# A change to a kernel

A Trainium2 kernel in raw Bass. Each change is traced through the code before it is run; then its result is given, and at the end why.

## The inputs

From the reference program:

~~~python
D_MODEL = 1024
BATCH = 1
SEQ = 256
DEPTH = 2
N_META = 16
D_CONV = 512
CONV_A_WIDTH = 3
DN_HEADS = 4
DN_HEAD_DIM = 128
DN_DIM = DN_HEADS * DN_HEAD_DIM
DN_CONV_WIDTH = 4
DN_CHUNK = 64
D_MIX = D_CONV + DN_DIM
IN_DIM = 3 * D_CONV + 4 * DN_DIM + 2 * DN_HEADS
SWA_HEADS = 16
SWA_KV_HEADS = 4
SWA_HEAD_DIM = 64
SWA_WINDOW = 128
SWA_BLOCK = 128
D_FF = 2816
FFN_CONV_WIDTH = 3
EPS = 1e-6
N_EVEN = (DEPTH + 1) // 2
N_ODD = DEPTH // 2
N_HEADS = 16
HEAD_DIM = D_MODEL // N_HEADS
D_FF_2 = 4 * D_MODEL
N_MIXERS = 2
N_A_LAYERS = (DEPTH + 1) // 2
N_B_LAYERS = DEPTH // 2
NUM_BUCKETS = 32
MAX_DISTANCE = 128
MOBA_BLOCK = 256
MOBA_TOPK = 3
MOBA_Q_CHUNK = 64
DSA_Q_LORA = 256
DSA_KV_LORA = 256
IDX_HEADS = 8
IDX_DIM = 64
DSA_TOPK_MAX = 256
DSA_Q_CHUNK = 128
DSA_IN_DIM = DSA_Q_LORA + DSA_KV_LORA + IDX_DIM + IDX_HEADS
NEG = -1e30
_drawn_inputs = setup_inputs
def setup_inputs(seed=0):
    out = dict(first_inputs(seed))
    for name, value in second_inputs(seed + 1).items():
        if name != "x":
            out[name + "_2"] = value
    return out
def setup_inputs(seed=0):
    import zlib
    import numpy as np
    out = dict(_drawn_inputs(seed))
    spreads = {}
    factors = {'swa_q_norm_w': 5.555,
     'swa_k_norm_w': 5.458,
     'swa_sinks': 8.0,
     'dsa_g_q_2': 3.002,
     'dsa_g_kv_2': 4.969}
    for name, (base, spread) in spreads.items():
        noise = np.random.default_rng([zlib.crc32(name.encode()), seed]).standard_normal(out[name].shape)
        drawn = base * np.exp(spread * noise) if base else spread * noise
        out[name] = __import__('jax').numpy.asarray(drawn.astype(out[name].dtype))
    for name, factor in factors.items():
        out[name] = (out[name] * factor).astype(out[name].dtype)
    return out
~~~

## The kernel

This version passes the check below. Parts that the changes do not touch are left out, as marked.

~~~python
from contextlib import ExitStack
import numpy as np
import concourse.bass as bass
from concourse import mybir
F32 = mybir.dt.float32
F32R = mybir.dt.float32r
ALU = mybir.AluOpType
ACT = mybir.ActivationFunctionType
AX_X = mybir.AxisListType.X
P = 128
D = 1024
KD = D // P
META = 16
SEQ = 256
T = META + SEQ
# ... lines 16 to 18 left out
EPS = 1e-6
NEG = -1e30
GONE = -3e38
TOPK = 64
HEADS = 16
HD = 64
BUCKETS = 32
CH = ((0, META), (META, P), (META + P, P))
# ... lines 27 to 38 left out
RING = 4
BANKS = 4
AHEAD = 3
# ... lines 42 to 62 left out
        self.piece0, self.tile0 = piece0, tile0
# ... lines 64 to 72 left out
LIN, NPIECES = plan()
WIDTHS = [lin.width for lin in LIN.values() for _ in range(lin.pieces)]
IN_UP = 3
def build(nc, x_t, weights, params_d, consts_d, rel_scratch, out_t):
    ctx = ExitStack()
    with ctx:
        sems = {}
        def S(name):
            if name not in sems:
                sems[name] = ctx.enter_context(nc.semaphore(name))
            return sems[name]
# ... lines 84 to 104 left out
        y_hi = sb("y_hi", [P, KD, T], F32R)
        y_lo = sb("y_lo", [P, KD, T], F32R)
# ... lines 107 to 112 left out
        eps = sb("eps", [P, 1])
        gb = sb("gb", [P, 2, IN_UP + T])
        cb = sb("cb", [P, 2, T])
        sg = sb("sg", [P, 2, T])
        vr = sb("vr", [P, 2, T])
        av = sb("av", [P, 2, T])
        small = sb("small", [P, 64])
# ... lines 120 to 135 left out
        def C(name, n=P):
            a, w = CONST_AT[name]
            return cst[0:n, a:a + w]
        def prm_col(name, j=0, n=P):
            a = PARAM_AT[name][0] + j
            return prm[0:n, a:a + 1] if isinstance(a, int) else prm[0:n, bass.ds(a, 1)]
        bank = [ctx.enter_context(nc.psum_tensor(f"bank{i}", [P, 512], F32)) for i in range(8)]
        ident = C("ident")
# ... lines 144 to 148 left out
        evac_done = S("evac_done")
        x_hi_ready, x_lo_ready = S("x_hi_ready"), S("x_lo_ready")
        y_hi_ready, y_lo_ready = S("y_hi_ready"), S("y_lo_ready")
# ... lines 152 to 161 left out
        Y0 = {"mix_out": 0, "swa_out": 8, "moba_out": 16, "dsa_q": 24, "dsa_out": 28}
# ... lines 163 to 196 left out
        def act_round(act, g, i=0, step=RING):
            if g >= END_PIECE:
                return
            slot, turn = at_piece(g, i, step)
            act.wait_ge(landed[slot], 16 * (g // RING + 1) + i * (16 * step // RING))
            if g >= RING:
                act.wait_ge(piece_used, g - RING + 1 + i * step)
            nc.scalar.activation(w_hi[:, slot, 0:WIDTHS[g]], raw[:, slot, 0:WIDTHS[g]],
                                 ACT.Copy).then_inc(hi_ready, 1)
        def dve_rest(dve, g, i=0, step=RING):
            if g >= END_PIECE:
                return
            slot, _ = at_piece(g, i, step)
            dve.wait_ge(hi_ready, g + 1 + i * step)
            nc.vector.tensor_tensor(w_lo[:, slot, 0:WIDTHS[g]], raw[:, slot, 0:WIDTHS[g]],
                                    w_hi[:, slot, 0:WIDTHS[g]].bitcast(F32),
                                    ALU.subtract).then_inc(lo_ready, 1)
        def wait_tile(eng, lin, t, i=0, step=0):
# ... lines 215 to 226 left out
        def pe_tile(pe, lin, t, i=0, step=0, ready=None, part=None):
            a, n = cols(lin.name, t)
            out = tile_bank(lin, t)[:, 0:n]
            part = part or (0, lin.chunks)
            if part[0] == 0 and lin.tile0 + t >= BANKS:
                behind = 2 if lin in (LIN["swa_in"], LIN["moba_in"]) else BANKS
                pe.wait_ge(evac_done, lin.tile0 + t - behind + 1 + i * step)
            for q in range(lin.per_tile):
                g = lin.piece0 + t // lin.per_piece * lin.per_tile + q
                slot = g % RING
                pe.wait_ge(lo_ready, g + 1 + i * (step * lin.per_tile // lin.per_piece))
                k = lin.chunks // lin.per_tile
                for c in range(max(0, part[0] - q * k), min(k, part[1] - q * k)):
                    w0 = (t % lin.per_piece * k + c) * P
                    whi, wlo = w_hi[:, slot, w0:w0 + P], w_lo[:, slot, w0:w0 + P]
                    chunk = q * k + c
                    if ready is not None:
                        ready(chunk)
                    xh, xl = inputs(lin.name, chunk, t)
                    end = chunk == lin.chunks - 1
                    nc.tensor.matmul(out, whi, xh, start=(chunk == 0), stop=False)
                    nc.tensor.matmul(out, whi, xl, start=False, stop=False)
                    mm = nc.tensor.matmul(out, wlo, xh, start=False, stop=end)
                if t % lin.per_piece == lin.per_piece - 1 and part[0] < (q + 1) * k <= part[1]:
                    mm.then_inc(piece_used, 1)
                elif lin.per_piece > 1 and t % lin.per_piece < lin.per_piece - 1:
                    mm.then_inc(S("part_done"), 1)
        def norm_sum(pe, name):
# ... lines 255 to 257 left out
            nc.tensor.matmul(bank[4][:, 0:n], C("ones"), acc[:, a:a + n], start=True,
                             stop=True).then_inc(ms_done, 1)
        def pe_linear(pe, name, tiles=None):
            lin = LIN[name]
            tiles = tiles or lin.tiles
            def ready(c):
                if name in NORMS:
                    pe.wait_ge(x_lo_ready, 8 * NORMS[name] + c + 1)
                elif name in A0:
                    pe.wait_ge(a_lo_ready, A0[name] + c + 1)
                elif name == "dsa_k":
# ... lines 269 to 275 stand in the diff
            for t in range(begun, min(4, tiles)):
                pe_tile(pe, lin, t, ready=ready if t == 0 else None)
                if name == "mix_in" and t == 2:
                    pe.wait_ge(S("ones_loaded"), 16)
                    norm_sum(pe, name)
                if name == "mix_in" and t == 3:
                    pe.wait_ge(loaded, 16)
                    nc.tensor.matmul(bank[7][0:HEADS, 0:VLEN],
                                     prm[0:BUCKETS, PARAM_AT["rel"][0]:PARAM_AT["rel"][0] + HEADS],
                                     C("onehot", BUCKETS), start=True, stop=True).then_inc(S("rel_done"), 1)
# ... lines 286 to 288 left out
            if lin.per_piece == 1 and rounds > 0:
                with pe.Fori(0, rounds) as i:
                    for t in range(4):
                        pe_tile(pe, lin, 4 + t, i, 4)
# ... lines 293 to 295 left out
            for t in rest:
                pe_tile(pe, lin, t)
        def act_std(act, name):
# ... lines 299 to 301 left out
            nc.scalar.activation(std[:, 0:n], bank[4][:, 0:n], ACT.Sqrt, bias=eps[:, 0:1],
                                 scale=1.0 / D).then_inc(std_done, 1)
        def dve_rstd(dve, name):
# ... lines 305 to 307 left out
            nc.vector.reciprocal(rstd[:, 0:n], std[:, 0:n]).then_inc(rstd_done, 1)
# ... lines 309 to 312 left out
        def act_x_hi(act, name, c):
            nc.scalar.activation(x_hi[:, c, :], h[:, c, :], ACT.Copy,
                                 scale=norm_w(name, c)).then_inc(x_hi_ready, 1)
        def dve_x_lo(dve, name, c):
            dve.wait_ge(x_hi_ready, 8 * NORMS[name] + c + 1)
            nc.vector.scalar_tensor_tensor(out=x_lo[:, c, :], in0=h[:, c, :], scalar=norm_w(name, c),
                                           in1=x_hi[:, c, :].bitcast(F32), op0=ALU.mult,
                                           op1=ALU.subtract).then_inc(x_lo_ready, 1)
        pool_count = [0]
        def pool_link(pool, ins):
            pool_count[0] += 1
            ins.then_inc(pool_own, 1)
            pool.wait_ge(pool_own, pool_count[0])
        def pool_squares(pool, c):
            if c == 0:
                ins = nc.gpsimd.tensor_tensor(acc[:], h[:, c, :], h[:, c, :], ALU.mult)
            else:
                pool_link(pool, nc.gpsimd.tensor_tensor(sq[:], h[:, c, :], h[:, c, :], ALU.mult))
                ins = nc.gpsimd.tensor_tensor(acc[:], acc[:], sq[:], ALU.add)
            if c == KD - 1:
                ins.then_inc(acc_done, 1)
# ... lines 334 to 336 left out
        def dve_link(dve, ins):
            dve_count[0] += 1
            ins.then_inc(dve_own, 1)
            dve.wait_ge(dve_own, dve_count[0])
        def act_link(act, ins):
            act_count[0] += 1
            ins.then_inc(act_own, 1)
            act.wait_ge(act_own, act_count[0])
        def dve_resid(dve, name):
# ... lines 346 to 348 left out
            for t in range(lin.tiles):
# ... lines 350 to 354 left out
                nc.vector.tensor_tensor(h[:, t, a:a + n], tile_bank(lin, t)[:, 0:n], h[:, t, a:a + n],
                                        ALU.add).then_inc(evac_done, 1)
# ... lines 357 to 364 left out
        def act_resid(act, name):
            lin = LIN[name]
            for t in range(lin.tiles):
# ... lines 368 to 370 left out
                act.wait_ge(evac_done, lin.tile0 + t + 1)
# ... lines 372 to 393 left out
        def dve_gated(dve, name):
# ... lines 395 to 403 left out
            def low(j, i):
                dve.wait_ge(a_hi_ready, a0 + j + 1 + 2 * i)
                nc.vector.tensor_tensor(a_lo[:, j + 2 * i, c0:], av[:, j % 2, c0:],
                                        a_hi[:, j + 2 * i, c0:].bitcast(F32),
                                        ALU.subtract).then_inc(a_lo_ready, 1)
            def slot_a(j, i):
# ... lines 410 to 416 left out
                nc.vector.tensor_tensor(gb[:, j % 2, IN_UP + g0:], tile_bank(lin, 2 * j)[:, 0:n], rstd[:, g0:],
                                        ALU.mult).then_inc(evac_done, 1)
            def slot_b(j, i):
# ... lines 420 to 422 left out
                nc.vector.scalar_tensor_tensor(out=cb[:, j % 2, c0:], in0=g[:, IN_UP - 1 + c0:IN_UP - 1 + T],
                                               scalar=conv_w(name, 1, j + 2 * i), in1=cb[:, j % 2, c0:],
                                               op0=ALU.mult, op1=ALU.add).then_inc(S("tap2_done"), 1)
                wait_tile(dve, lin, 2 * j + 1, i, 4)
                nc.vector.tensor_tensor(vr[:, j % 2, c0:], tile_bank(lin, 2 * j + 1)[:, 0:T - c0], rstd[:, c0:],
                                        ALU.mult).then_inc(evac_done, 1)
                dve.wait_ge(S("tap2_done"), p0 + j + 1 + 2 * i)
                nc.vector.scalar_tensor_tensor(out=cb[:, j % 2, c0:], in0=g[:, IN_UP - 2 + c0:IN_UP - 2 + T],
                                               scalar=conv_w(name, 0, j + 2 * i), in1=cb[:, j % 2, c0:],
                                               op0=ALU.mult, op1=ALU.add).then_inc(S("conv_done"), 1)
# ... lines 433 to 437 left out
        def act_gated(act, name):
# ... lines 439 to 442 left out
            def high(j, i):
                act.wait_ge(a_ready, p0 + j + 1 + 2 * i)
                nc.scalar.activation(a_hi[:, j + 2 * i, c0:], av[:, j % 2, c0:],
                                     ACT.Copy).then_inc(a_hi_ready, 1)
# ... lines 447 to 452 left out
            def slot_b(j, i):
                act_round(act, lin.piece0 + 2 * j + 1 + AHEAD, i, 4)
                act.wait_ge(evac_done, lin.tile0 + 2 * j + 1 + 4 * i)
                nc.scalar.activation(cb[:, j % 2, c0:], gb[:, j % 2, IN_UP + c0:], ACT.Copy,
                                     scale=conv_w(name, 2, j + 2 * i)).then_inc(S("tap_done"), 1)
# ... lines 458 to 477 left out
        oT = place(where[y_hi.name] + 4 * T, "oT", [P, 4, T])[0]
        pb, _ = place(u_at + 12 * T + 3 * 4 * T, "pb", [P, 2, 512])
        state, _ = place(squares_at + 3 * 3 * 512, "state", [P, 2, 4, P])
        xm, _ = place(u_at + 8 * T, "xm", [P, 2, 512])
        xt, _ = place(u_at + 12 * T + 2 * 4 * T, "xt", [P, 2, 512])
        rr, at = place(where[y_lo.name] + 4 * T, "rr", [P, 512])
        vn, _ = place(at, "vn", [P, 512])
# ... lines 485 to 497 left out
                    slot(t, i)
        def dn_w(tap, f):
            return prm_col("dn_conv", tap * QKV + f)
        INV_BANKS = {1: (bank[0][:, :], bank[5][:, :], bank[6][:, :]),
                     2: (bank[1][:, :], bank[7][:, :], bank[2][:, :]),
                     0: tuple(bank[4][:, 4 * META * i:4 * META * (i + 1)] for i in range(3))}
        BC = (bank[0], bank[1], bank[2], bank[7])
        ROWS = [(x, n) for x in (8, 4) for n in range(3)]
# ... lines 506 to 511 stand in the diff
        p_ready = [S(f"p_ready{n}") for n in range(3)]
        y_done = [S(f"y_done{n}") for n in range(3)]
        xt_ready = [S(f"xt_ready{n}") for n in range(3)]
        def by_head(ap):
            return ap.rearrange("p (h c) -> p h c", h=4)
        def yt_bank(n):
            return INV_BANKS[n][2][:, 0:4 * CH[n][1]]
        def half(ap, level, odd):
            return ap.rearrange("p (g x b) -> p g x b", x=2, b=1 << (level - 1))[:, :, odd, :]
        def odd_of(n, level):
            c = CH[n][1]
# ... lines 523 to 528 left out
        def dve_mix(dve, name):
            lin = LIN[name]
            def conv(t, i, *between):
                g = gb[:, t % 2, :]
                dve.wait_ge(S("mix_tap3"), t + 1 + 4 * i)
                taps = ((2, S("mix_tap2")), (1, S("mix_tap1")), (0, S("mix_conv")))
                for (tap, done), other in zip(taps, between):
                    nc.vector.scalar_tensor_tensor(
                        out=cb[:, t % 2, :], in0=g[:, tap:tap + T], scalar=dn_w(tap, t + 4 * i),
                        in1=cb[:, t % 2, :], op0=ALU.mult, op1=ALU.add).then_inc(done, 1)
# ... lines 539 to 541 left out
            def slot(t, i):
                def read_out():
                    wait_tile(dve, lin, t, i, 4)
                    nc.vector.tensor_tensor(gb[:, t % 2, IN_UP:], tile_bank(lin, t)[:, 0:T], rstd[:],
                                            ALU.mult).then_inc(evac_done, 1)
# ... lines 547 to 554 left out
            def plain(t, dst, n=P):
                wait_tile(dve, lin, t)
                nc.vector.tensor_tensor(dst, tile_bank(lin, t)[0:n, 0:T], rstd[0:n, :],
                                        ALU.mult).then_inc(evac_done, 1)
            def side(k):
                t = SIDE0 + k
                j, part = (k - 4) // 3, (k - 4) % 3
                if k < 4:
                    plain(t, zs[:, k, :])
                else:
                    plain(t, (vr[:, 0, :], vr[:, 1, :], sg[:, 0, :])[part])
                dve_rest(dve, lin.piece0 + t + AHEAD)
                if k < 4:
                    return
                if part == 1 and j:
                    y_low(dve, "mix_out", j - 1, av[:, (j - 1) % 2, :])
                if part == 2:
                    dve.wait_ge(S("glu_tap"), j + 1)
                    g = gb[:, j % 2, :]
                    for tap in (1, 0):
                        dve_link(dve, nc.vector.scalar_tensor_tensor(
                            out=cb[:, j % 2, :], in0=g[:, 1 + tap:1 + tap + T],
                            scalar=prm_col("conv_a", tap * 4 + j), in1=cb[:, j % 2, :],
                            op0=ALU.mult, op1=ALU.add))
                    dve.wait_ge(evac_done, lin.tile0 + t + 1)
                    nc.vector.tensor_tensor(av[:, j % 2, :], cb[:, j % 2, :], sg[:, 0, :],
                                            ALU.mult).then_inc(S("y_ready"), 1)
                if k == SIDES - 1:
                    y_low(dve, "mix_out", 3, av[:, 1, :])
            mix_slots(dve, slot)
            dve.wait_ge(S("rel_done"), 1)
            nc.vector.tensor_tensor(relv[:], bank[7][0:HEADS, 0:VLEN], C("future", HEADS),
                                    ALU.add).then_inc(S("rel_ready"), 1)
# ... lines 588 to 598 left out
            for t0, c in CH:
                nc.vector.tensor_tensor_scan(ba[0:4, t0:t0 + c], C("ones", 4)[:, 0:1].to_broadcast([4, c]),
                                             g3[0:4, t0:t0 + c], 0.0, ALU.mult,
                                             ALU.add).then_inc(S("rows_ready"), 1)
            dve_link(dve, nc.vector.tensor_scalar(g1[32:36, :], g1[32:36, :], 1.0, None, ALU.add))
            nc.vector.reciprocal(ba[32:36, :], g1[32:36, :]).then_inc(S("rows_ready"), 1)
# ... lines 605 to 613 left out
            nc.vector.reciprocal(l2r[0:8, :], l2s[:]).then_inc(S("l2_ready"), 1)
# ... lines 615 to 624 left out
            for n, (t0, c) in enumerate(CH):
                for hd in range(4):
                    ins = nc.vector.tensor_scalar(dm[0:c, n, hd * c:(hd + 1) * c], decb[0:c, hd, t0:t0 + c],
                                                  colsb[0:c, n, hd:hd + 1], 0.0, ALU.subtract, ALU.min)
                ins.then_inc(S("diff_ready"), 1)
                nc.vector.tensor_copy(dlast[:, n, :], decb[:, :, t0 + c - 1]).then_inc(S("dlast_ready"), 1)
            dve.wait_ge(S("dlast_ready"), 3)
            nc.vector.tensor_tensor(kdc[:], dlast[:], colsb[:, :, 0:4], ALU.subtract).then_inc(
# ... lines 633 to 637 left out
            for n, (t0, c) in enumerate(CH):
# ... lines 639 to 648 left out
                dve_link(dve, nc.vector.tensor_tensor(qk_t[0:c, n, 0:w], bank[5 + n][0:c, 0:w],
                                                      dm[0:c, n, 0:w], ALU.mult))
                q3 = qk_t[0:c, n, 0:w].rearrange("p (h c) -> p h c", h=4)
                nc.vector.tensor_tensor(q3, q3, C("incl", c)[:, 0:c].unsqueeze(1).to_broadcast([c, 4, c]),
                                        ALU.mult).then_inc(S("qk_t_ready"), 1)
            side(7)
            for level, n in INVERSE:
                t0, c = CH[n]
                w = 4 * c
                if n == 1 and 2 <= level <= 6:
                    side(7 + level)
                if level == 1:
                    dve.wait_ge(bt_ready[n], 1)
                    nc.vector.tensor_tensor(by_head(xt_of(n)[0:c, 0:w]),
                                            ident[0:c, 0:c].unsqueeze(1).to_broadcast([c, 4, c]),
                                            by_head(bt[0:c, n, 0:w]), ALU.subtract).then_inc(xt_ready[n], 1)
                    if n == 0:
                        side(8)
                    continue
                dve.wait_ge(y_done[n], level - 1)
                if level < LEVELS[n]:
                    x = half(xm_of(n)[0:c, 0:w], level, 0)
                    nc.vector.tensor_tensor(x, x, half(INV_BANKS[n][1][0:c, 0:w], level, 0),
                                            ALU.subtract).then_inc(S("x_ready"), 1)
# ... lines 673 to 718 stand in the diff
                                    ALU.subtract).then_inc(y_lo_ready, 1)
        def act_mix(act, name):
            lin = LIN[name]
            def silu(t, i):
                act.wait_ge(S("mix_conv"), t + 1 + 4 * i)
                nc.scalar.activation(qkv[:, t + 4 * i, :], cb[:, t % 2, :],
                                     ACT.Silu).then_inc(S("mix_silu"), 1)
            def slot(t, i):
                act_round(act, lin.piece0 + t + AHEAD, i, 4)
# ... lines 728 to 733 left out
            def tap3(t, i):
                act.wait_ge(evac_done, lin.tile0 + t + 1 + 4 * i)
                if t > 1:
                    act.wait_ge(S("mix_silu"), t - 1 + 4 * i)
                nc.scalar.activation(cb[:, t % 2, :], gb[:, t % 2, IN_UP:], ACT.Copy,
                                     scale=dn_w(3, t + 4 * i)).then_inc(S("mix_tap3"), 1)
            def side(k):
                t = SIDE0 + k
                j, part = (k - 4) // 3, (k - 4) % 3
                act_round(act, lin.piece0 + t + AHEAD)
                if k < 4:
                    act.wait_ge(evac_done, lin.tile0 + t + 1)
                    nc.scalar.activation(zs[:, k, :], zs[:, k, :], ACT.Silu).then_inc(S("z_ready"), 1)
                elif part == 0 and j:
                    y_high(act, "mix_out", j - 1, av[:, (j - 1) % 2, :], j)
                elif part == 2:
                    act.wait_ge(S("glu_ready"), j + 1)
                    nc.scalar.activation(cb[:, j % 2, :], gb[:, j % 2, IN_UP:], ACT.Copy,
                                         scale=prm_col("conv_a", 8 + j)).then_inc(S("glu_tap"), 1)
                if k == SIDES - 1:
                    y_high(act, "mix_out", 3, av[:, 1, :], 4)
# ... lines 755 to 761 left out
            act.wait_ge(evac_done, lin.tile0 + BA + 1)
            act_link(act, nc.scalar.activation(g1[0:4, :], braw[0:4, :], ACT.Abs,
                                               bias=prm_col("dt_bias", 0, 4)))
# ... lines 765 to 767 left out
            nc.scalar.activation(g2[0:4, :], g1[0:4, :], ACT.Ln, bias=1.0).then_inc(S("gates_act"), 1)
# ... lines 769 to 771 left out
            nc.scalar.activation(l2s[:], bank[5][0:8, 0:T], ACT.Sqrt, bias=eps[0:8, 0:1],
                                 scale=1.0).then_inc(S("l2_std"), 1)
            side(4)
            for hd in range(4):
                act.wait_ge(S("bc_done"), hd + 1)
                nc.scalar.activation(decb[:, hd, :], BC[hd][:, 0:T], ACT.Copy).then_inc(
                    S("decb_ready"), 1)
                nc.scalar.activation(expb[:, hd, :], BC[hd][:, 0:T], ACT.Exp).then_inc(
# ... lines 780 to 784 left out
            nc.scalar.activation(glast[:], dlast[:], ACT.Exp).then_inc(S("exps_ready"), 1)
# ... lines 786 to 791 left out
            side(6)
            for i, (x, n) in enumerate(ROWS):
                c = CH[n][1]
                if i == 3:
                    act.wait_ge(S("qk_t_ready"), 3)
                    side(7)
                act.wait_ge(S("rows_done"), i + 1)
                for hd in range(4):
                    hs = slice(hd * P, (hd + 1) * P)
                    ins = nc.scalar.activation(
                        (bv if x == 8 else kd)[0:c, n, hs], bank[4 - 4 * (i % 2)][0:c, hs], ACT.Copy,
                        scale=colsb[0:c, n, 32 + hd:33 + hd] if x == 8 else kdc[0:c, n, hd:hd + 1])
                ins.then_inc(S("rows_read"), 1)
            for level, n in INVERSE:
                t0, c = CH[n]
                w = 4 * c
                act.wait_ge(p_done[n], level)
                if level == 1:
                    nc.scalar.activation(xm_of(n)[0:c, 0:w], INV_BANKS[n][0][0:c, 0:w],
                                         ACT.Copy).then_inc(p_ready[n], 1)
                else:
                    act.wait_ge(S("cleared"), 4)
                    nc.scalar.activation(half(p_of(n)[0:c, 0:w], level, 0), half(INV_BANKS[n][0][0:c, 0:w], level, 0),
# ... lines 815 to 834 stand in the diff
            act.wait_ge(S("y_ready"), count)
            nc.scalar.activation(y_hi[:, c, a:a + n], y, ACT.Copy).then_inc(y_hi_ready, 1)
        def pool_mix(pool, name):
            nc.gpsimd.memset(ba[:], 0.0).then_inc(S("cleared"), 1)
            nc.gpsimd.memset(colsb[:], 0.0).then_inc(S("cleared"), 1)
            nc.gpsimd.memset(l2r[:], 0.0).then_inc(S("cleared"), 1)
            for f in range(8):
                pool.wait_ge(S("mix_silu"), f + 1)
                nc.gpsimd.tensor_tensor(sqb[:, f, :], qkv[:, f, :], qkv[:, f, :],
                                        ALU.mult).then_inc(S("sqk_ready"), 1)
            def glu(j):
                pool.wait_ge(evac_done, LIN[name].tile0 + A0_TILE + 3 * j + 2)
                nc.gpsimd.tensor_tensor(gb[:, j % 2, IN_UP:], vr[:, 0, :], vr[:, 1, :],
                                        ALU.mult).then_inc(S("glu_ready"), 1)
# ... lines 849 to 851 left out
            nc.gpsimd.tensor_tensor(expb[:], qkv[:, 0:4, :], expb[:], ALU.mult).then_inc(S("qd_ready"), 1)
            for level, n in INVERSE:
                t0, c = CH[n]
# ... lines 855 to 861 left out
                m = C("levels", c)[:, (level - 1) * P:(level - 1) * P + c]
                nc.gpsimd.tensor_tensor(by_head(bt[0:c, n, 0:w]), by_head(a_t[0:c, n, 0:w]),
                                        m.unsqueeze(1).to_broadcast([c, 4, c]),
                                        ALU.mult).then_inc(bt_ready[n], 1)
                if (level, n) == (1, 0):
                    nc.gpsimd.memset(pb0[:], 0.0)
                    nc.gpsimd.memset(pb[:], 0.0).then_inc(S("cleared"), 1)
                    pool.wait_ge(S("cleared"), 4)
                if level >= 3 and n == (0 if level <= LEVELS[0] else 2):
                    for m in (1, 2, 0):
                        if level <= LEVELS[m]:
                            pool.wait_ge(y_done[m], level - 2)
# ... lines 874 to 881 stand in the diff
            pe_linear(pe, name, SIDE0)
            def side(k):
                if k >= 4:
                    pe.wait_ge(evac_done, lin.tile0 + SIDE0 + k)
                pe_tile(pe, lin, SIDE0 + k)
            for k in range(4):
                side(k)
            for f in range(8):
                pe.wait_ge(S("sqk_ready"), f + 1)
                mm = nc.tensor.matmul(bank[5][0:8, 0:T], C("head128")[:, 7 - f:15 - f], sqb[:, f, :],
                                      start=(f == 0), stop=(f == 7))
            mm.then_inc(S("l2_sum"), 1)
            side(4)
            pe.wait_ge(S("rows_ready"), 4)
            for n, (t0, c) in enumerate(CH):
                tr = nc.tensor.transpose(bank[6][0:c, n * 36:(n + 1) * 36], ba[0:36, t0:t0 + c],
                                         ident[0:36, 0:36])
            tr.then_inc(S("cols_ps"), 1)
            for b in range(16):
                if b == 8:
                    side(5)
# ... lines 903 to 923 left out
            for i, (x, n) in enumerate(ROWS):
                t0, c = CH[n]
# ... lines 926 to 934 left out
            for level in range(1, 8):
                for n in (1, 2, 0):
                    if level > LEVELS[n]:
                        continue
                    t0, c = CH[n]
                    pbank = INV_BANKS[n][0]
                    if level == 1:
                        pe.wait_ge(xt_ready[n], 1)
                        for hd in range(4):
                            hs = slice(hd * c, (hd + 1) * c)
                            mm = nc.tensor.transpose(pbank[0:c, hs], xt_of(n)[0:c, hs], ident[0:c, 0:c])
                    else:
# ... lines 947 to 951 left out
                        for hd in range(4):
                            hs = slice(hd * c, (hd + 1) * c)
                            mm = nc.tensor.matmul(half(pbank[0:c, hs], level, 0), bt[0:c, n, hs],
                                                  half(xm_of(n)[0:c, hs], level, 0), start=True, stop=True)
                    mm.then_inc(p_done[n], 1)
                if level <= 5:
                    side(8 + level)
                for n in (1, 2, 0):
                    if level == 1 or level > LEVELS[n]:
                        continue
                    t0, c = CH[n]
                    pe.wait_ge(p_ready[n], level)
                    if level >= 3:
                        pe.wait_ge(S("odd_zero"), INVERSE.index((level, n)) - 5)
                    p = p_of(n)
                    for hd in range(4):
                        hs = slice(hd * c, (hd + 1) * c)
                        if level < LEVELS[n]:
                            nc.tensor.matmul(half(INV_BANKS[n][1][0:c, hs], level, 0), xt_of(n)[0:c, hs],
                                             half(p[0:c, hs], level, 0), start=True, stop=True)
# ... lines 972 to 977 stand in the diff
                    for hd in range(4):
# ... lines 979 to 984 stand in the diff
                    hs = slice(hd * P, (hd + 1) * P)
# ... lines 986 to 991 stand in the diff
                        pe.wait_ge(p_ready[0], LEVELS[0])
                    for hd in range(4):
                        hs = slice(hd * P, (hd + 1) * P)
                        mm = nc.tensor.matmul(bank[4][:, hs], kd[0:c, n, hs], vn[0:c, hs],
# ... lines 996 to 1024 stand in the diff
                self.slots, self.score_banks, self.outs, self.masked = slots, score_banks, outs, masked
                self.name, self.y, self.wa, self.wb = name, y, wa, wb
                self.first, self.extra = first, extra
                self.c0 = wa + extra
                self.q, self.k, self.v = q, k, v
                self.bias_a, self.bias_b, self.scale = bias_a, bias_b, scale
                self.sm, self.pt, self.st = tiles
# ... lines 1032 to 1072 left out
        def pair_values(pe, at, p, extra=None):
            at.wait(pe, "pt", 2 * p + 2)
            if p >= len(at.outs):
                pe.wait_ge(y_lo_ready, Y0[at.y] + p - len(at.outs) + 1)
# ... lines 1077 to 1085 left out
        def pair_reduce(dve, at, p):
            for j in range(2):
# ... lines 1088 to 1095 left out
                for (x, c0, w), src, bias in zip(at.parts(), (0, at.wa), (at.bias_a(u), at.bias_b(u))):
                    nc.vector.tensor_tensor_reduce(
                        out=at.slot(u)[:, c0:c0 + w], in0=at.score_bank(u)[:, src:src + w], in1=bias,
                        scale=at.scale(u, x), scalar=GONE, op0=ALU.add, op1=ALU.max,
# ... lines 1100 to 1104 left out
        def pair_norm(dve, at, p):
            for j in range(2):
                u = 2 * p + j
                at.wait(dve, "exp", 2 * u + 2)
                nc.vector.reciprocal(at.st[:, u, 6:8], at.st[:, u, 4:6]).then_inc(at.s["rec"], 1)
# ... lines 1110 to 1120 left out
        def pair_low(dve, at, p):
            dve.wait_ge(y_hi_ready, Y0[at.y] + p + 1)
            nc.vector.tensor_tensor(y_lo[:, p, META:T], at.out(p)[:, 0:SEQ],
                                    y_hi[:, p, META:T].bitcast(F32), ALU.subtract).then_inc(y_lo_ready, 1)
# ... lines 1125 to 1159 left out
        SWA_EARLY = 6
# ... lines 1161 to 1243 left out
        def act_swa(act, name):
            lin = LIN[name]
            def squares_mean(t):
                act.wait_ge(S("rq_sum"), t + 1)
                nc.scalar.activation(msm[:, 2 * t:2 * t + 2], bank[7][0:META, 64 + 2 * t:66 + 2 * t], ACT.Copy,
                                     bias=EPS, scale=1.0 / HD).then_inc(S("ms_ready"), 1)
                nc.scalar.activation(msv[:, 4 * t:4 * t + 4], bank[7][:, 4 * t:4 * t + 4], ACT.Copy, bias=EPS,
                                     scale=1.0 / HD).then_inc(S("ms_ready"), 1)
# ... lines 1252 to 1256 left out
            nc.scalar.activation(ks4[:], bank[5][0:4, 0:T], ACT.Sqrt, bias=eps[0:4, 0:1],
                                 scale=1.0 / HD).then_inc(S("swa_act"), 1)
# ... lines 1259 to 1327 left out
        def pe_swa(pe, name):
# ... lines 1329 to 1382 left out
            def early(c):
                pe.wait_ge(y_lo_ready, Y0["swa_out"] + c + 1)
# ... lines 1385 to 1425 left out
        MOBA_EARLY = 7
# ... lines 1427 to 1497 left out
        def pe_moba(pe, name):
# ... lines 1499 to 1508 left out
            def early(c):
                pe.wait_ge(y_lo_ready, Y0["moba_out"] + c + 1)
# ... lines 1511 to 1677 left out
        def act_dsa(act, name):
            lin, q, k, v = LIN[name], LIN["dsa_q"], LIN["dsa_k"], LIN["dsa_v"]
            def deviations(g):
                act.wait_ge(S("c_sum"), g + 1)
                nc.scalar.activation(c_std[:, 2 * g:2 * g + 2], bank[6][:, 384 + 2 * g:386 + 2 * g], ACT.Sqrt,
                                     bias=eps[:, 0:1], scale=1.0 / (2 * P)).then_inc(S("c_std_ready"), 1)
# ... lines 1684 to 1687 left out
            def keep(lin, t, dst, scale=1.0):
                wait_tile(act, lin, t)
                nc.scalar.activation(dst, tile_bank(lin, t)[:, 0:SEQ], ACT.Copy,
                                     scale=scale).then_inc(evac_done, 1)
# ... lines 1692 to 1734 left out
            for b in range(4):
                ins = nc.scalar.activation(vrow_d[:, b // 2, 512 * (b % 2):512 * (b % 2 + 1)], bank[4 + b][:],
# ... lines 1737 to 1752 left out
        def pe_dsa(pe, name):
# ... lines 1754 to 1822 left out
            def early(c):
                pe.wait_ge(y_lo_ready, Y0["dsa_out"] + c + 1)
# ... lines 1825 to 2002 left out
    lin = LIN[name]
# ... lines 2004 to 2089 left out
~~~

## The check

Each version is built for the chip and then run in the instruction-level simulator with its race detector on. The run must end, and the outputs must be finite and agree with the reference within bounds. A version can fail by a data race, a semaphore race, a deadlock, NaN or inf, wrong values, a read of memory that it has not written, or a refusal by the build. The simulator fills memory that was never written with NaN and refuses most reads of bytes that still belong to an earlier tile.

## Change 1, to the kernel above

~~~diff
--- before.py
+++ after.py
@@ -269,7 +269,7 @@
                     pe.wait_ge(y_lo_ready, Y0["dsa_q"] + 2 + c + 1)
                 else:
                     pe.wait_ge(y_lo_ready, Y0[name] + c + 1)
-            begun, chunk = {"swa_out": (2, SWA_EARLY), "moba_out": (3, MOBA_EARLY),
+            begun, chunk = {"mix_out": (3, MIX_EARLY), "swa_out": (2, SWA_EARLY), "moba_out": (3, MOBA_EARLY),
                             "dsa_out": (3, DSA_EARLY)}.get(name, (0, 0))
             for t in range(begun):
                 pe_tile(pe, lin, t, ready=ready if t == 0 else None, part=(chunk, KD))
@@ -506,6 +506,9 @@
         SIDE0 = 13
         SIDES = 16
         LEVELS = {0: 4, 1: 7, 2: 7}
+        MIX_EARLY = 3
+        o_std, o_rec = small[:, 40:52], small[:, 52:64]
+        O_SPREAD = (bank[6], bank[7], bank[4])
         INVERSE = [(level, n) for level in range(1, 8) for n in (1, 2, 0) if level <= LEVELS[n]]
         bt_ready = [S(f"bt_ready{n}") for n in range(3)]
         p_done = [S(f"p_done{n}") for n in range(3)]
@@ -673,46 +676,83 @@
                 x = half(xt_of(n)[0:c, 0:w], level, 1)
                 nc.vector.tensor_tensor(x, x, half(yt_bank(n)[0:c, :], level, 1),
                                         ALU.subtract).then_inc(xt_ready[n], 1)
+            def state_of(n):
+                dve.wait_ge(S("su_done"), n + 1)
+                for hd in range(4):
+                    hs = slice(hd * P, (hd + 1) * P)
+                    if n == 0:
+                        ins = nc.vector.tensor_copy(state[:, 0, hd, :], bank[4][:, hs])
+                    else:
+                        ins = nc.vector.scalar_tensor_tensor(
+                            out=state[:, n, hd, :], in0=state[:, n - 1, hd, :], scalar=glast[:, n, hd:hd + 1],
+                            in1=bank[4][:, hs], op0=ALU.mult, op1=ALU.add)
+                ins.then_inc(S("state_ready"), 1)
+            def residual(n):
+                c = CH[n][1]
+                dve.wait_ge(S("ks_done"), n)
+                for hd in range(4):
+                    hs = slice(hd * P, (hd + 1) * P)
+                    ins = nc.vector.scalar_tensor_tensor(
+                        out=rr[0:c, hs], in0=bank[0][0:c, hs], scalar=negc[0:c, n, hd:hd + 1],
+                        in1=bv[0:c, n, hs], op0=ALU.mult, op1=ALU.add)
+                ins.then_inc(S("r_ready"), 1)
+            def gated(n):
+                t0, c = CH[n]
+                dve.wait_ge(S("o_ready"), n + 1)
+                nc.vector.scalar_tensor_tensor(
+                    out=zs[:, :, t0:t0 + c], in0=oT[:, :, t0:t0 + c], scalar=prm_col("dn_norm"),
+                    in1=zs[:, :, t0:t0 + c], op0=ALU.mult, op1=ALU.mult).then_inc(S("oz_ready"), 1)
+            def o_reciprocal(n):
+                c = CH[n][1]
+                dve.wait_ge(S("on_std"), n + 1)
+                nc.vector.reciprocal(o_rec[0:c, 4 * n:4 * n + 4],
+                                     o_std[0:c, 4 * n:4 * n + 4]).then_inc(S("on_ready"), 1)
+            def o_scaled(n):
+                t0, c = CH[n]
+                dve.wait_ge(S("oz_ready"), n + 1)
+                dve.wait_ge(S("on_bc"), n + 1)
+                nc.vector.tensor_tensor(zs[:, :, t0:t0 + c], zs[:, :, t0:t0 + c], by_head(O_SPREAD[n][:, 0:4 * c]),
+                                        ALU.mult).then_inc(S("on_out"), 1)
+            def o_low(n):
+                t0, c = CH[n]
+                dve.wait_ge(*((S("on_hi"), n + 1) if n < 2 else (y_hi_ready, Y0["mix_out"] + 8)))
+                ins = nc.vector.tensor_tensor(y_lo[:, 4:8, t0:t0 + c], zs[:, :, t0:t0 + c],
+                                              y_hi[:, 4:8, t0:t0 + c].bitcast(F32), ALU.subtract)
+                if n == 2:
+                    ins.then_inc(y_lo_ready, 4)
             dve.wait_ge(S("rows_read"), 6)
             dve.wait_ge(S("negc_ready"), 1)
-            for n, (t0, c) in enumerate(CH):
-                if n:
-                    dve.wait_ge(S("ks_done"), n)
-                    for hd in range(4):
-                        hs = slice(hd * P, (hd + 1) * P)
-                        ins = nc.vector.scalar_tensor_tensor(
-                            out=rr[0:c, hs], in0=bank[0][0:c, hs], scalar=negc[0:c, n, hd:hd + 1],
-                            in1=bv[0:c, n, hs], op0=ALU.mult, op1=ALU.add)
-                    ins.then_inc(S("r_ready"), 1)
-                if n < 2:
-                    dve.wait_ge(S("su_done"), n + 1)
-                    for hd in range(4):
-                        hs = slice(hd * P, (hd + 1) * P)
-                        if n == 0:
-                            ins = nc.vector.tensor_copy(state[:, 0, hd, :], bank[4][:, hs])
-                        else:
-                            ins = nc.vector.scalar_tensor_tensor(
-                                out=state[:, n, hd, :], in0=state[:, n - 1, hd, :], scalar=glast[:, n, hd:hd + 1],
-                                in1=bank[4][:, hs], op0=ALU.mult, op1=ALU.add)
-                    ins.then_inc(S("state_ready"), 1)
-                    dve.wait_ge(S("state_ready"), n + 1)
-            dve.wait_ge(S("o_ready"), 3)
             dve.wait_ge(S("z_ready"), 4)
-            for hd in range(4):
-                nc.vector.scalar_tensor_tensor(out=zs[:, hd, :], in0=oT[:, hd, :], scalar=prm_col("dn_norm"),
-                                               in1=zs[:, hd, :], op0=ALU.mult,
-                                               op1=ALU.mult).then_inc(S("oz_ready"), 1)
-            side(14)
-            dve.wait_ge(S("on_std"), 1)
-            nc.vector.reciprocal(l2r[0:4, :], l2s[0:4, :]).then_inc(S("on_ready"), 1)
-            side(15)
-            dve.wait_ge(S("oz_ready"), 4)
-            for hd in range(4):
-                dve.wait_ge(S("on_bc"), hd + 1)
-                nc.vector.tensor_tensor(zs[:, hd, :], zs[:, hd, :], bank[4 + hd][:, 0:T],
-                                        ALU.mult).then_inc(S("y_ready"), 1)
-            for hd in range(4):
-                y_low(dve, "mix_out", 4 + hd, zs[:, hd, :])
+            dve_rest(dve, lin.piece0 + SIDE0 + 14 + AHEAD)
+            state_of(0)
+            gated(0)
+            residual(1)
+            plain(SIDE0 + 14, vr[:, 1, :])
+            dve.wait_ge(S("state_ready"), 1)
+            state_of(1)
+            y_low(dve, "mix_out", 2, av[:, 0, :])
+            o_reciprocal(0)
+            residual(2)
+            dve_rest(dve, lin.piece0 + SIDE0 + 15 + AHEAD)
+            gated(1)
+            o_reciprocal(1)
+            dve.wait_ge(S("glu_tap"), 4)
+            for tap in (1, 0):
+                dve_link(dve, nc.vector.scalar_tensor_tensor(
+                    out=cb[:, 1, :], in0=gb[:, 1, 1 + tap:1 + tap + T],
+                    scalar=prm_col("conv_a", tap * 4 + 3), in1=cb[:, 1, :],
+                    op0=ALU.mult, op1=ALU.add))
+            gated(2)
+            plain(SIDE0 + 15, sg[:, 0, :])
+            dve.wait_ge(evac_done, lin.tile0 + SIDE0 + 16)
+            nc.vector.tensor_tensor(av[:, 1, :], cb[:, 1, :], sg[:, 0, :], ALU.mult).then_inc(S("y_ready"), 1)
+            o_reciprocal(2)
+            o_scaled(0)
+            o_scaled(1)
+            y_low(dve, "mix_out", 3, av[:, 1, :])
+            o_scaled(2)
+            for n in range(3):
+                o_low(n)
         def y_low(dve, name, c, y, a=0, n=T):
             dve.wait_ge(y_hi_ready, Y0[name] + c + 1)
             nc.vector.tensor_tensor(y_lo[:, c, a:a + n], y, y_hi[:, c, a:a + n].bitcast(F32),
@@ -815,20 +855,34 @@
                                          ACT.Copy).then_inc(p_ready[n], 1)
                 if level <= 6 and n == (0 if level <= LEVELS[0] else 2):
                     side(7 + level)
+            def o_deviation(n):
+                c = CH[n][1]
+                act.wait_ge(S("on_sum"), n + 1)
+                nc.scalar.activation(o_std[0:c, 4 * n:4 * n + 4], bank[5][0:c, 4 * n:4 * n + 4], ACT.Sqrt,
+                                     bias=eps[0:c, 0:1], scale=1.0 / P).then_inc(S("on_std"), 1)
+            act_round(act, lin.piece0 + SIDE0 + 14 + AHEAD)
             for n, (t0, c) in enumerate(CH):
                 act.wait_ge(S("vn_done"), n + 1)
                 nc.scalar.activation(vn[0:c, :], bank[1][0:c, :], ACT.Copy).then_inc(S("vn_ready"), 1)
+                if n == 1:
+                    act_round(act, lin.piece0 + SIDE0 + 15 + AHEAD)
+                if n == 2:
+                    o_deviation(1)
                 act.wait_ge(S("ot_done"), n + 1)
-                nc.scalar.activation(oT[:, :, t0:t0 + c], bank[2][:, 0:4 * c].rearrange(
-                    "p (h c) -> p h c", h=4), ACT.Copy).then_inc(S("o_ready"), 1)
-                if n == 2:
-                    side(14)
-            act.wait_ge(S("on_sum"), 1)
-            nc.scalar.activation(l2s[0:4, :], bank[5][0:4, 0:T], ACT.Sqrt, bias=eps[0:4, 0:1],
-                                 scale=1.0 / P).then_inc(S("on_std"), 1)
-            side(15)
-            for hd in range(4):
-                y_high(act, "mix_out", 4 + hd, zs[:, hd, :], 5 + hd)
+                o = by_head(bank[2][:, 0:4 * c])
+                nc.scalar.activation(oT[:, :, t0:t0 + c], o, ACT.Copy).then_inc(S("o_ready"), 1)
+                nc.scalar.activation(qkv[:, 8:12, t0:t0 + c], o, ACT.Square).then_inc(S("osq_ready"), 1)
+                if n == 1:
+                    o_deviation(0)
+                    act.wait_ge(S("glu_ready"), 4)
+                    nc.scalar.activation(cb[:, 1, :], gb[:, 1, IN_UP:], ACT.Copy,
+                                         scale=prm_col("conv_a", 8 + 3)).then_inc(S("glu_tap"), 1)
+            o_deviation(2)
+            y_high(act, "mix_out", 3, av[:, 1, :], 4)
+            for n, (t0, c) in enumerate(CH):
+                act.wait_ge(S("on_out"), n + 1)
+                nc.scalar.activation(y_hi[:, 4:8, t0:t0 + c], zs[:, :, t0:t0 + c], ACT.Copy).then_inc(
+                    *((S("on_hi"), 1) if n < 2 else (y_hi_ready, 4)))
         def p_of(n):
             return pb0[:, :] if n == 0 else pb[:, n - 1, :]
         def y_high(act, name, c, y, count, a=0, n=T):
@@ -874,8 +928,6 @@
                             nc.gpsimd.memset(odd_of(m, level - 1), 0.0).then_inc(S("odd_zero"), 1)
                 if (level, n) in ((2, 0), (5, 2)):
                     glu(1 + (2, 5).index(level))
-            pool.wait_ge(S("o_ready"), 3)
-            nc.gpsimd.tensor_tensor(qkv[:, 8:12, :], oT[:], oT[:], ALU.mult).then_inc(S("osq_ready"), 1)
             glu(3)
         def pe_mix(pe, name):
             lin = LIN[name]
@@ -972,6 +1024,30 @@
                         mm = nc.tensor.matmul(half(yt_bank(n)[0:c, hs], level, 1), p[0:c, hs],
                                               half(xt_of(n)[0:c, hs], level, 1), start=True, stop=True)
                     mm.then_inc(y_done[n], 1)
+            out = LIN["mix_out"]
+            def side_part(k, a, b):
+                if a == 0:
+                    pe.wait_ge(evac_done, lin.tile0 + SIDE0 + k)
+                pe_tile(pe, lin, SIDE0 + k, part=(a, b))
+            def o_sums(n):
+                t0, c = CH[n]
+                pe.wait_ge(S("osq_ready"), n + 1)
+                if n:
+                    pe.wait_ge(S("on_std"), n)
+                for hd in range(4):
+                    mm = nc.tensor.matmul(bank[5][0:c, 4 * n + hd:4 * n + hd + 1], qkv[:, 8 + hd, t0:t0 + c],
+                                          C("ones")[:, 0:1], start=True, stop=True)
+                mm.then_inc(S("on_sum"), 1)
+            def o_spread(n):
+                c = CH[n][1]
+                pe.wait_ge(S("on_ready"), n + 1)
+                for hd in range(4):
+                    mm = nc.tensor.matmul(O_SPREAD[n][:, hd * c:(hd + 1) * c],
+                                          o_rec[0:c, 4 * n + hd:4 * n + hd + 1].to_broadcast([c, P]),
+                                          ident[0:c, 0:c], start=True, stop=True)
+                mm.then_inc(S("on_bc"), 1)
+            def early(c):
+                pe.wait_ge(y_lo_ready, Y0["mix_out"] + c + 1)
             for n, (t0, c) in enumerate(CH):
                 if n:
                     pe.wait_ge(S("state_ready"), n)
@@ -979,6 +1055,8 @@
                         mm = nc.tensor.matmul(bank[0][0:c, hd * P:(hd + 1) * P], qkv[:, 4 + hd, t0:t0 + c],
                                               state[:, n - 1, hd, :], start=True, stop=True)
                     mm.then_inc(S("ks_done"), 1)
+                    side_part(13 + n, *((3, 6), (0, 3))[n - 1])
+                    o_sums(n - 1)
                     pe.wait_ge(S("r_ready"), n)
                 pe.wait_ge(xt_ready[n], LEVELS[n])
                 for hd in range(4):
@@ -986,6 +1064,9 @@
                     mm = nc.tensor.matmul(bank[1][0:c, hs], xt_of(n)[0:c, hd * c:(hd + 1) * c],
                                           rr[0:c, hs] if n else bv[0:c, n, hs], start=True, stop=True)
                 mm.then_inc(S("vn_done"), 1)
+                side_part(*((14, 0, 2), (14, 6, 8), (15, 3, 5))[n])
+                if n == 2:
+                    o_spread(0)
                 pe.wait_ge(S("vn_ready"), n + 1)
                 if n < 2:
                     if n == 0:
@@ -996,29 +1077,30 @@
                                               start=True, stop=True)
                     mm.then_inc(S("su_done"), 1)
                 if n:
-                    pe.wait_ge(S("o_ready"), n)
+                    pe.wait_ge(S("osq_ready"), n)
                     pe.wait_ge(S("qd_ready"), 1)
                 else:
                     pe.wait_ge(xt_ready[2], LEVELS[2])
                 for hd in range(4):
-                    out = bank[2][:, hd * c:(hd + 1) * c]
+                    ot = bank[2][:, hd * c:(hd + 1) * c]
                     if n:
-                        nc.tensor.matmul(out, state[:, n - 1, hd, :], expb[:, hd, t0:t0 + c], start=True,
+                        nc.tensor.matmul(ot, state[:, n - 1, hd, :], expb[:, hd, t0:t0 + c], start=True,
                                          stop=False)
-                    mm = nc.tensor.matmul(out, vn[0:c, hd * P:(hd + 1) * P],
+                    mm = nc.tensor.matmul(ot, vn[0:c, hd * P:(hd + 1) * P],
                                           qk_t[0:c, n, hd * c:(hd + 1) * c], start=(n == 0), stop=True)
                 mm.then_inc(S("ot_done"), 1)
-            side(14)
-            pe.wait_ge(S("osq_ready"), 1)
-            for hd in range(4):
-                mm = nc.tensor.matmul(bank[5][0:4, 0:T], C("head128")[:, 7 - hd:11 - hd],
-                                      qkv[:, 8 + hd, :], start=(hd == 0), stop=(hd == 3))
-            mm.then_inc(S("on_sum"), 1)
-            side(15)
-            pe.wait_ge(S("on_ready"), 1)
-            for hd in range(4):
-                nc.tensor.matmul(bank[4 + hd][:, 0:T], ident[:, hd:hd + 1].to_broadcast([P, P]),
-                                 l2r[:], start=True, stop=True).then_inc(S("on_bc"), 1)
+                if n == 0:
+                    side_part(14, 2, 3)
+            side_part(15, 5, 8)
+            o_spread(1)
+            pe_tile(pe, out, 0, ready=early, part=(0, MIX_EARLY))
+            o_sums(2)
+            pe.wait_ge(S("osq_ready"), 3)
+            pe_tile(pe, out, 1, part=(0, MIX_EARLY))
+            pe.wait_ge(S("state_ready"), 2)
+            o_spread(2)
+            pe.wait_ge(evac_done, lin.tile0 + SIDE0 + SIDES)
+            pe_tile(pe, out, 2, part=(0, MIX_EARLY))
         class Pairs:
             def __init__(self, name, y, wa, wb, first, extra, q, k, v, bias_a, bias_b, scale, tiles,
                          slots=4, score_banks=((bank[2], bank[3]),), outs=(bank[6],), masked=False):
~~~

### Trace

1. Hunks in order.
 - `pe_linear`: `"mix_out": (3, MIX_EARLY)`, so tiles 0 to 2 resume at chunk 3.
 - Constants: `MIX_EARLY = 3`, `o_std`/`o_rec` in `small[:, 40:64]`, `O_SPREAD` = banks 6, 7, 4.
 - `dve_mix`: chunk-wise state, residual, gating, reciprocal, scaling and low part, with sides 14 and 15 written inline.
 - `act_mix`: `Square` into `qkv[:, 8:12]`, `o_deviation`, early `act_round`, and hi parts per column range with `on_hi` or `y_hi_ready` by 4.
 - `pool_mix`: the square and its wait on `o_ready` 3 go.
 - `pe_mix`: side tiles 14 and 15 in parts, `o_sums` in bank 5, `o_spread`, early `mix_out` tiles.

2. Do the parts cover each tile? Tile 14 gets (0,2), (2,3), (3,6), (6,8); tile 15 gets (0,3), (3,5), (5,8). Each covers 0 to 8 once and in order. `part[0] < (q + 1) * k <= part[1]` fires once per tile, at (6,8) and (5,8). Early `mix_out` parts (0,3) do not fire, and (3,8) later fires once. Only chunk 0 has `start=True`. The Trainium skill's PSUM page says such a start clears has-written bits for its whole bank, so another start in the accumulating bank would be fatal. The matmuls interleaved with the side tiles go to banks 0, 1, 2, 4, 5, 6, 7. The side bank itself is in the left-out `tile_bank`, but the passing code already accumulates side tiles among all those banks in use, with one side tile live at a time, which leaves bank 3.

3. Ring. With `mix_in` at piece 0 and 29 tiles, `SIDE0+14+AHEAD` is 30 and `SIDE0+15+AHEAD` is 31. `act_round(30)` waits `piece_used` 27 (tile 26, side 13, issued in the inverse). `act_round(31)` waits 28, met by `side_part(14, 6, 8)`, which PE issues before waiting `vn_ready` 2. ACT has already issued that `vn_ready` 2 when it reaches the round, and before it waits `ot_done` 2. No cycle there. Pieces 29, 30, 31 stay for the early tiles, the fourth slot being tile 28's.

4. Run of the queues for a deadlock.
 - n=0: PE `vn_done` 1, side 14 part (evac 27 from side 13), `su_done` 1, `ot_done` 1. DVE `state_of(0)`, `gated(0)`.
 - n=1: PE waits `state_ready` 1, gives `ks_done` 1, `o_sums(0)` needs `osq_ready` 1. DVE `residual(1)` gives `r_ready` 1; PE `vn_done` 2, tile 27 ends, DVE `plain(27)` makes evac 28. PE `su_done` 2; DVE `state_of(1)`, `y_low` 2 (its hi part comes from ACT side 13), `o_reciprocal(0)` from `on_std` 1, given by ACT after `osq_ready` 2.
 - n=2: PE waits `state_ready` 2, then evac 28, `osq_ready` 2, `on_std` 1: all met. DVE `residual(2)`, `dve_rest(31)`, `gated(1)`. ACT `vn_ready` 3 then `o_deviation(1)`, with `on_sum` 2 already issued. PE `o_spread(0)` has `on_ready` 1.
 - Tail: PE `o_spread(1)` needs `on_ready` 2, out tile 0 needs `y_lo_ready` 3, `o_sums(2)` needs `osq_ready` 3 and `on_std` 2. DVE `gated(2)`, `plain(28)`, `o_reciprocal(2)` give `on_ready` 3. No queue waits on something behind itself.

5. Does Pool's removed wait expose `glu(3)`? It still waits evac 17+9+2 = 28, so `vr[:, 1, :]` is written. It overwrites `gb[:, 1]`, last read for j=1 by side 9 on DVE; evac 28 comes later on that queue. ACT waits `glu_ready` 4 before the tap into `cb[:, 1]`, whose j=1 reader precedes it as well. `plain(27)` writing `vr[:, 1]` needs `glu(2)` finished; side 12's `glu_tap` 3 orders it. Closed.

6. Bank 5. `o_sums(n)` waits `on_std` n, so ACT's read precedes PE's next write. For n=0, the last DVE read of bank 5 is the level 6 subtract, before `state_ready` 1, which PE has waited for. Each sum is a single matmul with `start=True` on its own column, so cleared bits lose nothing. Output rows `0:c` are what `o_std[0:c]` reads.

7. `O_SPREAD`. Bank 6 was read by the level 7 `yt_bank(1)` subtract; PE waits `xt_ready[1]` 7 at n=1, and `o_spread(0)` comes at n=2. Bank 7 was read before level 7 of chunk 2; `xt_ready[2]` 7 is waited at n=0. Bank 4 was read by `state_of(1)`; `state_ready` 2 is waited. The product with `ident[0:c, 0:c]` puts `o_rec[j]` in column j of all partitions. Widths 64, 512, 512 fit a bank of 512 fp32.

8. Bank 2: is the second ACT read covered? PE now waits `osq_ready`, incremented by the `Square` which is the later read. The squares overwrite `qkv[:, 8:12]`, which held v and then `xm`; the readers of v fed the rows, and ACT waited `rows_done` 6; the inverse's uses of `xm` come before the `ot_done` that ACT waits for.

9. Early `mix_out` banks depend on the left-out `tile_bank`. If they are 0, 1, 2: bank 0 is free by `r_ready` 2, bank 1 by `vn_ready` 3, bank 2 by `osq_ready` 3. If they are 1, 2, 3: `vn_ready` 3, `osq_ready` 3 before tile 1, and evac 29 before tile 2. Both readings hold.

10. Aliases. `xt` and `pb` fit only if `place` counts 4-byte words, so `oT` is `y_hi` chunks 4 to 7, and `rr`/`vn` lie in `y_lo` chunks 4 to 7. ACT writes `y_hi[:, 4:8]` after `on_out`, which follows `gated(2)`, the last `oT` reader. `o_low` writes `y_lo[:, 4:8]` after `o_ready` 3, hence after `ot_done` 3, PE's last read of `vn`; `rr` ended at `vn_done` 3. Early matmuls read only chunks 0 to 2.

11. Same-engine hazards on DVE: the VectorE page warns that a read after write there needs a semaphore. `state_of(1)` has `state_ready` 1, `o_scaled` has `oz_ready`, the taps use `dve_link`, the `sg` product waits evac 29, and `o_low` waits on ACT, which waited `on_out`. All covered.

12. Totals: `y_hi_ready` 4+4 = 8, `y_lo_ready` 4+4 = 8, `y_ready` 4 where it was 8. Any later `y_high` caller with its own count stands in left-out lines, as do other users of `small[:, 40:64]`. Neither is settled by printed code, and nothing printed conflicts.

13. The riskiest new access is the early `mix_out` accumulation into a bank lately read by ACT, closed by `pe.wait_ge(S("osq_ready"), 3)` together with `vn_ready` 3. No printed line gives a fault, so the forecast is a pass, with the unseen `small` columns and `y_ready` counts as the remaining doubt.

Verdict before the run: it passes the check (chance of passing: 76 in 100).

### Result

The version passed the check. It also gave the right result on a Trainium2 chip.

## Why change 1 passed

A near version failed with a data race:

~~~text
PsumBankConflict: PSUM bank conflict (core 0): PE WRITE(bank5) and the earlier Activation READ(bank5) both use PSUM bank 5, partitions 0-31, and nothing orders them: the earlier instruction is Activation instruction #153 and engine PE is only synchronized with Activation instructions through #152.
Prior Instruction I-1335 : ACT Activation wait:S[on_sum]>=1 out=[dt.float32@small_69_set+40:[[64, 16], [1, 4]]] in=[dt.float32@bank5_set:[[512, 16], [1, 4]], dt.float32@eps_63_set:[[1, 16], [1, 1]], 0.0078125, 0] func=ActivationFunctionType.Sqrt  update:S[on_std]++1
[cut]
~~~

From that version to this one:

~~~diff
--- before.py
+++ after.py
@@ -1033,4 +1033,6 @@
                 t0, c = CH[n]
                 pe.wait_ge(S("osq_ready"), n + 1)
+                if n:
+                    pe.wait_ge(S("on_std"), n)
                 for hd in range(4):
                     mm = nc.tensor.matmul(bank[5][0:c, 4 * n + hd:4 * n + hd + 1], qkv[:, 8 + hd, t0:t0 + c],
~~~

The tightest place is the reuse of bank 5. `o_sums(n)` writes columns `4 * n + hd`, and `o_deviation(n)` reads the same bank on ACT. The columns of different chunks are disjoint, but the PSUM page says a conflict goes by bank and quadrant, not by address.

At n == 1, ACT issues the copy to `oT`, then the `Square` that increments `osq_ready`, then `o_deviation(0)`. So `osq_ready` at 2, the wait of `o_sums(1)`, covers ACT only through that `Square`. The `Sqrt` comes after it. The added `pe.wait_ge(S("on_std"), n)` covers the read itself.

The near version lacks exactly that wait. Its message names ACT #153, the `Sqrt` with `S[on_sum]>=1` that reads 16 rows by 4 columns of bank 5 and increments `on_std`. PE is synchronized only through #152, which by the ACT order is the chunk 1 `Square`. The PE write is likely `o_sums(1)`, since the message does not print that instruction.

For `o_sums(2)` the wait adds nothing: `o_deviation(1)` stands before the chunk 2 `Square`, so `osq_ready` at 3 already covers it. The deciding rule comes from the message and the PSUM page.

The trace in hindsight. The forecast was right. Step 6 decided it: it names the `on_std` wait as what puts ACT's read of bank 5 before PE's next write, which is the wait whose absence failed in the near version. Step 13 ranked another place, the early `mix_out` accumulation, as riskiest. Steps 2 and 9 rested on the left-out `tile_bank`, step 3 on an assumed `mix_in` piece 0, step 10 on the left-out `place`, and step 12 on unseen users of `small[:, 40:64]` and later `y_ready` counts. The pass shows that none of these doubts broke the checked run, without showing which bank layout holds.

To carry over. When a PSUM bank is written in turns by PE and read by ACT between them, check that what PE waits for covers that read: a semaphore incremented by that read or by a later ACT activation covers it, waited for by PE directly or through another engine that waited for it; an increment from an ACT instruction issued just before the read does not cover it, even where the columns differ.
